# A change to a kernel

A Trainium2 kernel in raw Bass. Each change is traced through the code before it is run; then its result is given, and at the end why.

## The inputs

From the reference program:

~~~python
D_MODEL = 1024
BATCH = 1
SEQ = 256
DEPTH = 2
EPS = 1e-6
HEAD_DIM = 64
ROPE_THETA = 10000.0
BLOCK = 128
SWA_HEADS = 8
SWA_KV_HEADS = 2
SWA_WINDOW = BLOCK
DSA_HEADS = 8
DSA_KV_HEADS = 2
IDX_HEADS = 4
IDX_DIM = 64
DSA_TOPK = 256
RET_HEADS = 4
RET_KEY_DIM = 64
RET_VAL_DIM = 128
RET_CHUNK = 128
POOL_WINDOWS = (2, 4, 8, 16)
POOL_GROUP_DIM = 128
N_BRANCH = 4
BRANCH_WIDTH = 512
MEM_LEN = 256
X_HEADS = 4
X_HEAD_DIM = D_MODEL // X_HEADS
D_FF = (7 * D_MODEL) // 2
N_EXPERTS = 8
TOP_K = 2
IN_SIZES = (
    SWA_HEADS * HEAD_DIM, SWA_KV_HEADS * HEAD_DIM, SWA_KV_HEADS * HEAD_DIM,
    DSA_HEADS * HEAD_DIM, DSA_KV_HEADS * HEAD_DIM, DSA_KV_HEADS * HEAD_DIM,
    IDX_HEADS * IDX_DIM, IDX_DIM, IDX_HEADS,
    RET_HEADS * RET_KEY_DIM, RET_HEADS * RET_KEY_DIM, RET_HEADS * RET_VAL_DIM, RET_HEADS * RET_VAL_DIM,
    len(POOL_WINDOWS) * POOL_GROUP_DIM,
    N_BRANCH * D_MODEL,
)
D_IN = sum(IN_SIZES)
kernel_name = "hybrid_gated_parallel_mixer_block"
def setup_inputs(seed: int = 0) -> dict:
    key = jax.random.key(seed)
    ks = jax.random.split(key, 24)
    f32 = jnp.float32
    n_dense = (DEPTH + 1) // 2
    n_moe = DEPTH // 2
    n_pool = len(POOL_WINDOWS)
    xw = X_HEADS * X_HEAD_DIM
    def dense(k, shape, fan_in):
        return jax.random.normal(k, shape, f32) * (fan_in ** -0.5)
    def gain(k, shape, scale=0.02):
        return 1.0 + scale * jax.random.normal(k, shape, f32)
    return {
        "x": jax.random.normal(ks[0], (BATCH, SEQ, D_MODEL), f32),
        "mem": jax.random.normal(ks[1], (BATCH, MEM_LEN, D_MODEL), f32),
        "positions": jnp.arange(SEQ, dtype=jnp.int32)[None, :]
        + jax.random.randint(ks[2], (BATCH, 1), 0, 1024, dtype=jnp.int32),
        "norm_mix": gain(ks[3], (DEPTH, D_MODEL)),
        "w_in": dense(ks[4], (DEPTH, D_MODEL, D_IN), D_MODEL),
        "attn_sink": 0.5 * jax.random.normal(ks[5], (DEPTH, SWA_HEADS), f32),
        "w_branch": dense(ks[6], (DEPTH, N_BRANCH, BRANCH_WIDTH, D_MODEL), BRANCH_WIDTH),
        "w_out": dense(ks[7], (DEPTH, D_MODEL, D_MODEL), D_MODEL),
        "pool_w": dense(ks[8], (DEPTH, n_pool, POOL_GROUP_DIM, POOL_GROUP_DIM), POOL_GROUP_DIM),
        "pool_scale": gain(ks[9], (DEPTH, n_pool * POOL_GROUP_DIM), 0.1),
        "norm_cross": gain(ks[10], (DEPTH, D_MODEL)),
        "norm_mem": gain(ks[11], (DEPTH, D_MODEL)),
        "w_xq": dense(ks[12], (DEPTH, D_MODEL, xw), D_MODEL),
        "w_xkv": dense(ks[13], (DEPTH, D_MODEL, 2 * xw), D_MODEL),
        "w_xo": dense(ks[14], (DEPTH, xw, D_MODEL), xw),
        "norm_ffn": gain(ks[15], (DEPTH, D_MODEL)),
        "dense_w_gu": dense(ks[16], (n_dense, D_MODEL, 2 * D_FF), D_MODEL),
        "dense_w_down": dense(ks[17], (n_dense, D_FF, D_MODEL), D_FF),
        "router_w": dense(ks[18], (n_moe, D_MODEL, N_EXPERTS), D_MODEL),
        "moe_w_gu": dense(ks[19], (n_moe, N_EXPERTS, D_MODEL, 2 * D_FF), D_MODEL),
        "moe_w_down": dense(ks[20], (n_moe, N_EXPERTS, D_FF, D_MODEL), D_FF),
        "norm_final": gain(ks[21], (D_MODEL,)),
    }
def setup_inputs(seed=0):
    import zlib
    import numpy as np
    out = dict(_drawn_inputs(seed))
    spreads = {}
    factors = {'attn_sink': 4.372, 'norm_cross': 2.667, 'norm_final': 2.747}
    for name, (base, spread) in spreads.items():
        noise = np.random.default_rng([zlib.crc32(name.encode()), seed]).standard_normal(out[name].shape)
        drawn = base * np.exp(spread * noise) if base else spread * noise
        out[name] = __import__('jax').numpy.asarray(drawn.astype(out[name].dtype))
    for name, factor in factors.items():
        out[name] = (out[name] * factor).astype(out[name].dtype)
    return out
~~~

## The kernel

This version passes the check below. Parts that the changes do not touch are left out, as marked.

~~~python
import math
from contextlib import ExitStack
import numpy as np
import concourse.bass as bass
from concourse import mybir
F32 = mybir.dt.float32
F32R = mybir.dt.float32r
I32 = mybir.dt.int32
U32 = mybir.dt.uint32
ALU = mybir.AluOpType
ACT = mybir.ActivationFunctionType
AX = mybir.AxisListType
P = 128
# ... lines 14 to 31 left out
SPLIT_SLOTS = 3
UNIT = 512
# ... lines 34 to 42 left out
        for half in range(2):
# ... lines 44 to 54 left out
        self.sem, self.steps = sem, list(steps)
    def at(self, turn, step):
        return turn * len(self.steps) + (self.steps.index(step) + 1)
# ... lines 58 to 70 left out
def build(nc, x_in, mem_in, positions, norm_mix, w_in, attn_sink, w_branch, w_out, pool_w, pool_scale,
          norm_cross, norm_mem, w_xq, w_xkv, w_xo, norm_ffn, dense_w_gu, dense_w_down, router_w,
          moe_w_gu, moe_w_down, norm_final, out):
    DEPTH, D = norm_mix.shape
    T = x_in.shape[1]
    NT = T // P
    KD = D // P
    E, F = moe_w_down.shape[1], moe_w_down.shape[2]
    UNITS = F // UNIT
# ... lines 80 to 82 left out
    CH = {c.name: c for c in CHUNKS}
# ... lines 84 to 86 left out
    assert MIX_BLOCKS % CYCLE == 0 and FFN_BLOCKS % CYCLE == 0 and CYCLE == 2 * RAW_SLOTS == 2 * SPLIT_SLOTS
# ... lines 88 to 92 left out
    with ctx:
        def sb(name, shape, dt=F32):
            return ctx.enter_context(nc.sbuf_tensor(name, shape, dt))
        def sem(name):
            return ctx.enter_context(nc.semaphore(name))
# ... lines 98 to 103 left out
        w_hi = sb("w_hi", [P, SPLIT_SLOTS, 4, UNIT], F32R)
        w_lo = sb("w_lo", [P, SPLIT_SLOTS, 4, UNIT], F32R)
# ... lines 106 to 132 left out
        zeros = sb("zeros", [P, P], F32R)
# ... lines 134 to 136 left out
        pos_f = sb("pos_f", [P, NT])
# ... lines 138 to 180 left out
        y_sb = view(flat_heads, 2048, D)
        pick = view(flat_heads, 3072, NT, P)
        wpick = view(flat_heads, 3328, NT, P)
        wpick_t = view(flat_heads, 3584, NT, P)
# ... lines 185 to 203 left out
        bank = [ctx.enter_context(nc.psum_tensor(f"bank{i}", [P, 512], F32)) for i in range(8)]
        def acc(c, t):
            return bank[2 * c.parity + t]
        def small(name):
            return bank[4 + small_bank[name]]
# ... lines 209 to 217 left out
        block_used = sem("block_used")
# ... lines 219 to 261 left out
        y_copied = Signal(sem("y_copied"), ["y"])
        pick_ready = Signal(sem("pick_ready"), ["pick", "weighted"])
        gather_full = Signal(sem("gather_full"), ["low", "high"])
        gather_hi = Signal(sem("gather_hi"), ["low", "high"])
        gather_lo = Signal(sem("gather_lo"), ["low", "high"])
        picks_full = Signal(sem("picks_full"), ["picks"])
        picks_copied = Signal(sem("picks_copied"), ["picks"])
        scatter_full = Signal(sem("scatter_full"), ["t0", "t1"])
        scatter_added = Signal(sem("scatter_added"), ["t0", "t1"])
        route_full = sem("route_full")
        route_dve = sem("route_dve")
        route_act = sem("route_act")
        routed = sem("routed")
        N_SMALL_LOADS = 10
        LAYER_6, MIX_6, FFN_6 = LAYER_BLOCKS // CYCLE, MIX_BLOCKS // CYCLE, FFN_BLOCKS // CYCLE
        def number(b):
            return b[0] * CYCLE + b[1]
        def slot(b):
            return b[1] % RAW_SLOTS
# ... lines 281 to 286 left out
        def plus(b, k):
            return (b[0], b[1] + k)
        def chunk_block(layer, c, i):
            return (layer * LAYER_6, c.first_block + i)
        def gu_block(base, u):
            return (base, 0) if isinstance(u, int) and u == 0 else (base + (u - 1), 4)
        def down_block(base, u):
            return (base, FFN_BLOCKS - 2) if isinstance(u, int) and u == UNITS - 1 else (base + (u + 1), 2)
        DENSE_BASE = MIX_6
        EXPERTS_BASE = LAYER_6 + MIX_6
        def job_base(j):
            return j * FFN_6 + EXPERTS_BASE
        def chunk_source(name, i, layer):
# ... lines 300 to 319 left out
            if name.startswith("gate"):
                branch, half = "ABCD".index(name[4]), int(name[5])
                return w1(w_in, 3908 + branch * 1024 + half * 512, 512)
            if name.startswith("up"):
                branch, half = "ABCD".index(name[2]), int(name[3])
                return w_branch[bass.ds(layer, 1), branch, :, half * 512:(half + 1) * 512].rearrange(
# ... lines 326 to 332 left out
        def down_source(w, e, unit, half):
            return w[bass.ds(e, 1), bass.ds(unit * UNIT, UNIT), half * 512:(half + 1) * 512].rearrange(
# ... lines 335 to 346 left out
        def used_at(b):
            return number(b) + (1 + SPLIT_SLOTS)
        def chunk_at(layer, name):
            return used_at((layer * LAYER_6, CH[name].last_block))
# ... lines 351 to 355 left out
        def _(sp):
# ... lines 357 to 368 left out
            start(sink_sb[:, :, :], attn_sink.rearrange("(a l) h -> a l h", a=1).broadcast_to([P, DEPTH, 8]))
            start(pw[:, :, :], pool_w[0].rearrange("g c d -> c g d"), pool_w_landed)
            def load_block(b, src, width=UNIT, alone=False):
                sp.wait_ge(lo_done, number(b) + 1)
# ... lines 373 to 375 left out
            def load_first_expert_block(b, src):
                if expert_slot(b) < RAW_SLOTS:
                    sp.wait_ge(lo_done, number(b) + 1)
# ... lines 379 to 381 left out
            def load_expert_block(b, src):
                sp.wait_ge(lo_done, number(b) + (1 + RAW_SLOTS - EXPERT_SLOTS))
                sp.dma_start(expert_raw[expert_slot(b)], src).then_inc(expert_landed[expert_slot(b)], 16)
            def load_gu(w, e, u, base, load):
                for j in range(4):
                    load(plus(gu_block(base, u), j), gu_source(w, e, u, j // 2, j % 2))
            def load_down(w, e, u, base, load):
                for j in range(2):
                    load(plus(down_block(base, u), j), down_source(w, e, u, j))
            def load_ffn(w_gu, w_down, e, base, load):
                load_gu(w_gu, e, 0, base, load)
                with sp.Fori(1, UNITS) as u:
                    load_gu(w_gu, e, u, base, load)
                    load_down(w_down, e, u - 1, base, load)
                load_down(w_down, e, UNITS - 1, base, load)
            with sp.Fori(0, DEPTH) as layer:
# ... lines 398 to 408 left out
                with sp.Else():
                    load_gu(moe_w_gu[0], 0, 0, job_base(0), load_first_expert_block)
                    for j in range(4):
                        b = plus(gu_block(job_base(0), 1), j)
                        (load_first_expert_block if j < 2 else load_expert_block)(b, gu_source(moe_w_gu[0], 0, 1, j // 2, j % 2))
                    load_down(moe_w_down[0], 0, 0, job_base(0), load_expert_block)
                    with sp.Fori(2, UNITS) as u:
                        load_gu(moe_w_gu[0], 0, u, job_base(0), load_expert_block)
                        load_down(moe_w_down[0], 0, u - 1, job_base(0), load_expert_block)
                    load_down(moe_w_down[0], 0, UNITS - 1, job_base(0), load_expert_block)
                    with sp.Fori(1, E) as e:
                        load_ffn(moe_w_gu[0], moe_w_down[0], e, job_base(e), load_expert_block)
# ... lines 421 to 423 left out
            with sp.If(n_more > 0):
                with sp.Fori(0, n_more) as k:
                    e = sp.value_load(route_i[0:1, bass.ds(k, 1)], min_val=0, max_val=E - 1)
                    load_ffn(moe_w_gu[0], moe_w_down[0], e, job_base(k + E), load_expert_block)
            sp.nop()
            sp.dma_start(final_gain, norm_final.rearrange("(a d) -> a d", a=1).broadcast_to([P, D])).then_inc(final_landed, 16)
# ... lines 430 to 434 left out
        def _(gp):
# ... lines 436 to 447 left out
            step(gp.memset(f32_of(zeros[:, :]), 0.0))
            step(gp.iota(work[:, :].bitcast(I32), pattern=[[1, T]], base=0, channel_multiplier=-1))
            settle()
            step(gp.affine_select(out=ident[:, :], in_=ident[:, :], compare_op=ALU.not_equal, fill=1.0, base=0,
                                  pattern=[[-1, P]], channel_multiplier=1))
            settle()
            gp.affine_select(out=triu[:, :], in_=ones[:, :], compare_op=ALU.is_gt, fill=0.0, base=0,
# ... lines 455 to 469 left out
            for g in range(4):
                for m, n in ((pool_m0, 144), (pool_m1, P)):
                    step(gp.affine_select(out=m[:, g, :], in_=m[:, g, :], compare_op=ALU.is_ge, fill=0.0,
                                          base=2 ** (g + 1) - 1, pattern=[[-1, n]], channel_multiplier=1))
# ... lines 474 to 494 left out
            def added(layer, name, t, out, a, b):
                gp.tensor_tensor(out, a, b, ALU.add).then_inc(rope_add.sem, 1)
# ... lines 497 to 514 left out
        def _(act):
            def hi(b, width=UNIT):
                act.wait_ge(raw_landed[slot(b)], landed_at(b))
                act.wait_ge(block_used, number(b) + 1)
                act.activation(w_hi[:, slot(b), :, 0:width], raw[:, slot(b), :, 0:width], ACT.Copy).then_inc(hi_done, 1)
            def expert_hi(b):
                act.wait_ge(expert_landed[expert_slot(b)], expert_landed_at(b))
                act.wait_ge(block_used, number(b) + 1)
                act.activation(w_hi[:, slot(b), :, :], expert_raw[expert_slot(b)], ACT.Copy).then_inc(hi_done, 1)
# ... lines 524 to 528 left out
            def norm(turn, sig, dve_sig, pre, src, dst):
# ... lines 530 to 534 left out
                act.activation(dst[:, 0, :], src[:, 0, :], ACT.Copy, scale=rs[:, 0:1]).then_inc(sig.sem, 1)
# ... lines 536 to 538 left out
            act.activation(rw_hi[:, :, :], rw[:, :, :], ACT.Copy).then_inc(setup_split, 1)
# ... lines 540 to 547 left out
            def split_scaled(layer, name, dst, pairs):
                act.wait_ge(small_full.sem, small_full.at(layer, name))
                for i, (k, col) in enumerate(pairs):
                    ins = act.activation(dst[:, 0, k, :], small(name)[:, i * T:(i + 1) * T], ACT.Copy, scale=gn[:, col:col + 1])
                ins.then_inc(act_hi.sem, 1)
            def split_rows(layer, name, dst, t):
                act.wait_ge(small_full.sem, small_full.at(layer, name))
                act.activation(dst[:, :, t * P:(t + 1) * P],
                                         small(name)[:, :].rearrange("p (k n) -> p k n", k=4), ACT.Copy).then_inc(act_hi.sem, 1)
            def split_pair(layer, name, dst, q):
                act.wait_ge(small_full.sem, small_full.at(layer, name))
                act.activation(dst[:, 0, 2 * q:2 * q + 2, :],
                                         small(name)[:, :].rearrange("p (k n) -> p k n", k=2), ACT.Copy).then_inc(act_hi.sem, 1)
            def copy_small(layer, name, dst, n):
                act.wait_ge(small_full.sem, small_full.at(layer, name))
                src = small(name)[:, 0:n * P].rearrange("p (k n) -> p k n", k=n)
                act.activation(dst, src, ACT.Copy).then_inc(bank_sem(name), 1)
            def evac_copy(layer, c, dst, func=ACT.Copy):
                act.wait_ge(block_used, chunk_at(layer, c.name))
# ... lines 567 to 594 left out
            def cross_exps(layer, t):
# ... lines 596 to 598 left out
                for i in range(2):
                    for j in range(2):
                        h = 2 * i + j
                        ins = act.activation(xs_scores[:, h, :], small(f"xs{t}{i}")[:, j * T:(j + 1) * T],
                                             ACT.Exp, bias=snm[:, h:h + 1], scale=0.0625, accum_out=ssum[:, h:h + 1])
                    ins.then_inc(bank_sem(f"xs{t}{i}"), 1)
# ... lines 605 to 607 left out
            def slot_work(layer, name):
                if name == "pu":
                    evac_copy(layer, CH[name], pu_rv)
                elif name == "idx":
                    for i in range(2):
                        act.wait_ge(small_full.sem, small_full.at(layer, f"pool{i}"))
                        (act.activation(pooled_t[:, 2 * i:2 * i + 2, :],
                                               small(f"pool{i}")[:, :].rearrange("p (g n) -> p g n", g=2), ACT.Copy)).then_inc(bank_sem(f"pool{i}"), 1)
# ... lines 616 to 679 left out
                elif name == "upB1":
                    for q in range(4):
                        split_pair(layer, f"m{q}", stat0, q)
                    for k in range(KD):
                        ins = act.activation(stat1[:, 0, k, :], memT[:, k, :], ACT.Copy, scale=gn[:, 16 + k:17 + k])
# ... lines 685 to 697 left out
                if name == "xkv2":
                    for q in range(4):
                        act.wait_ge(small_full.sem, small_full.at(layer, f"xq{q}"))
                        (act.activation(qT_x[:, 2 * q:2 * q + 2, :],
                                               small(f"xq{q}")[:, :].rearrange("p (k n) -> p k n", k=2), ACT.Copy)).then_inc(bank_sem(f"xq{q}"), 1)
# ... lines 703 to 708 left out
                    for q in range(4):
                        split_pair(layer, f"xt{q}", stat1, q)
                elif name == "xo1":
                    act.wait_ge(acc_free[1].sem, acc_free[1].at(layer, "xo1"))
# ... lines 713 to 719 stand in the diff
                def silu(u):
                    act.wait_ge(block_used, used_at(plus(gu_block(base, u), 1)))
                    if not (isinstance(u, int) and u == 0):
                        act.wait_ge(s_hid.sem, s_hid.at(first + (u - 1), "hid"))
                    for t in range(tiles):
                        ins = act.activation(silu_g[:, t, :], bank[t][:, :], ACT.Silu)
                    ins.then_inc(s_silu.sem, 1)
                def transposed(u):
                    act.wait_ge(s_tr.sem, s_tr.at(first + u, "tr"))
                    for t in range(tiles):
                        src = bank[(4 if kind == 0 else 2) + t][:, :].rearrange("p (k n) -> p k n", k=4)
                        ins = act.activation(stat1[:, 0, 0:4, t * P:(t + 1) * P], src, ACT.Copy)
                    ins.then_inc(s_hi.sem, 1)
                def body(u, last):
# ... lines 734 to 760 stand in the diff
                    for k in range(4):
                        col = 24 + 4 * i + k
# ... lines 763 to 768 stand in the diff
            with act.Fori(0, DEPTH) as layer:
                hi_chunk(layer, CHUNKS[0])
                act.wait_ge(layer_consts.sem, layer_consts.at(layer, "sinks"))
                act.wait_ge(setup_full, 5)
# ... lines 773 to 778 left out
                    slot_work(layer, c.name)
                with act.If(layer == 0):
                    feed_forward(DENSE_BASE, 0, 0)
                with act.Else():
# ... lines 783 to 799 stand in the diff
        def _(dve):
            def lo(b, width=UNIT):
                dve.wait_ge(hi_done, number(b) + 1)
                dve.tensor_tensor(w_lo[:, slot(b), :, 0:width], raw[:, slot(b), :, 0:width],
                                  f32_of(w_hi[:, slot(b), :, 0:width]), ALU.subtract).then_inc(lo_done, 1)
            def expert_lo(b):
                dve.wait_ge(hi_done, number(b) + 1)
# ... lines 807 to 827 left out
            link(dve.tensor_copy(pos_f[:, :], pos_i[:, :]))
            for t in range(NT):
                link(dve.tensor_scalar(ang[:, t, :], inv_freq, pos_f[:, t:t + 1], None, ALU.mult))
            link(dve.tensor_scalar(turns_i, ang, 1.0 / TWO_PI, None, ALU.mult))
            link(dve.tensor_copy(turns_f, turns_i))
            link(dve.scalar_tensor_tensor(out=red, in0=turns_f, scalar=-PI2_A, in1=ang, op0=ALU.mult, op1=ALU.add))
            link(dve.scalar_tensor_tensor(out=red, in0=turns_f, scalar=-PI2_B, in1=red, op0=ALU.mult, op1=ALU.add))
            link(dve.scalar_tensor_tensor(out=red, in0=turns_f, scalar=-PI2_C, in1=red, op0=ALU.mult, op1=ALU.add))
            def wrap(r):
                for op, edge, by in ((ALU.is_gt, math.pi, -TWO_PI), (ALU.is_lt, -math.pi, TWO_PI)):
                    link(dve.tensor_scalar(over, r, edge, by, op, ALU.mult))
                    link(dve.tensor_tensor(r, r, over, ALU.add))
                link(dve.tensor_scalar(r, r, 3.1415925, -3.1415925, ALU.min, ALU.max))
            link(dve.tensor_scalar(red2, red, math.pi / 2, None, ALU.add))
# ... lines 842 to 845 left out
            dve.tensor_copy(gains[:, :], bank[0][:, 0:72]).then_inc(setup_free, 1)
# ... lines 847 to 853 left out
            for q in range(4):
                dve.wait_ge(setup_full, q + 2)
                dve.tensor_copy(memT[:, 2 * q:2 * q + 2, :],
                                bank[4 + q][:, :].rearrange("p (k n) -> p k n", k=2)).then_inc(setup_free, 1)
# ... lines 858 to 879 left out
            def rotate(layer, name):
                c = CH[name]
                dve.wait_ge(block_used, chunk_at(layer, name))
                for t in range(NT):
# ... lines 884 to 888 left out
                    for dst_at, src_at, h in parts:
# ... lines 890 to 892 left out
                        dve.tensor_tensor(r2[:, :, 0, :], v[:, :, 1, :], nsin1[:, t:t + 1, :].broadcast_to([P, h, 32]),
                                          ALU.mult)
                        dve.tensor_tensor(r2[:, :, 1, :], v[:, :, 0, :], sin1[:, t:t + 1, :].broadcast_to([P, h, 32]),
                                          ALU.mult)
                        ins = dve.tensor_tensor(r1, src[:, src_at:src_at + h * 64].rearrange("p (h d) -> p h d", h=h),
                                                cos2[:, t:t + 1, :].broadcast_to([P, h, 64]), ALU.mult)
# ... lines 899 to 908 left out
            def select(layer, t):
# ... lines 910 to 914 left out
                for h in range(4):
                    if h == 0:
                        ins = dve.tensor_scalar(w, relu_sb[:, 0, 0:nk], iw[:, t, 0:1], None, ALU.mult)
                    else:
                        ins = dve.scalar_tensor_tensor(out=w, in0=relu_sb[:, h, 0:nk], scalar=iw[:, t, h:h + 1], in1=w,
                                                       op0=ALU.mult, op1=ALU.add)
                    ins.then_inc(weigh.sem, 1)
                    dve.wait_ge(weigh.sem, weigh.at(layer, f"{t} head{h}"))
                dve.tensor_tensor(w, w, causal, ALU.add).then_inc(rank.sem, 1)
# ... lines 924 to 937 left out
                dve.tensor_tensor(m, m, causal, ALU.add).then_inc(rank.sem, 1)
            def soft_start(layer, g):
# ... lines 940 to 952 left out
                for i in range(banks):
                    name = f"s_{g}_{i}"
                    dve.wait_ge(small_full.sem, small_full.at(layer, name))
                    (dve.tensor_tensor(scores[:, i * hn:(i + 1) * hn, 0:nk],
                                              small(name)[:, :].rearrange("p (h n) -> p h n", h=hn),
                                              mask.rearrange("p (a n) -> p a n", a=1).broadcast_to([P, hn, nk]),
                                              ALU.add)).then_inc(bank_sem(name), 1)
# ... lines 960 to 971 left out
            def soft_end(layer, g):
                sig = soft_dve[g]
                if g[0] == "a":
                    dve.wait_ge(soft_act[g].sem, soft_act[g].at(layer, "sink exp"))
                    dve.tensor_tensor(ssum[:, :], ssum[:, :], ses[:, :], ALU.add).then_inc(sig.sem, 1)
# ... lines 977 to 980 left out
            def soft_out(layer, g):
# ... lines 982 to 987 left out
                (dve.tensor_tensor(heads(dst, 8), heads(small(name)[:, :], 8),
                                          sinv[:, :].rearrange("p (h a) -> p h a", a=1).broadcast_to([P, 8, 64]),
                                          ALU.mult)).then_inc(bank_sem(name), 1)
            def gated(layer, name):
                branch, half, c = name[2], int(name[3]), CH[name]
                cols = slice(half * 512, (half + 1) * 512)
                dve.wait_ge(acc_free[CH[f"gate{branch}{half}"].parity].sem, acc_free[CH[f"gate{branch}{half}"].parity].at(layer, f"gate{branch}{half}"))
                dve.wait_ge(block_used, chunk_at(layer, name))
# ... lines 996 to 1000 left out
                if branch != "D":
                    dve.tensor_tensor(merged[:, :, cols], merged[:, :, cols], gate[:, :, :], ALU.add).then_inc(up_added.sem, 1)
            def residual(layer, name):
                c, half = CH[name], int(name[-1])
                dve.wait_ge(block_used, chunk_at(layer, name))
                for t in range(NT):
                    xs = x[:, t, half * 512:(half + 1) * 512]
                    ins = dve.tensor_tensor(xs, xs, acc(c, t)[:, :], ALU.add)
                ins.then_inc(acc_free[c.parity].sem, 1)
            def cross_start(layer, t):
                for i in range(2):
                    dve.wait_ge(small_full.sem, small_full.at(layer, f"xs{t}{i}"))
                    ins = dve.tensor_reduce(smx[:, 2 * i:2 * i + 2],
                                            small(f"xs{t}{i}")[:, :].rearrange("p (h n) -> p h n", h=2), AX.X, ALU.max)
# ... lines 1015 to 1017 left out
            def cross_inv(layer, t):
                dve.wait_ge(bank_sem(f"xs{t}1"), emptied_at(layer, f"xs{t}1"))
                dve.reciprocal(sinv[:, 4 * t:4 * t + 4], ssum[:, 0:4]).then_inc(xsoft_dve.sem, 1)
            def cross_out(layer, t):
                dve.wait_ge(xsoft_dve.sem, xsoft_dve.at(layer, f"inv{t}"))
                for i in range(2):
                    name = f"xo{t}{i}"
                    dve.wait_ge(small_full.sem, small_full.at(layer, name))
                    (dve.tensor_tensor(
                        tok[:, t, i * 512:(i + 1) * 512].rearrange("p (h n) -> p h n", h=2),
                        small(name)[:, :].rearrange("p (h n) -> p h n", h=2),
                        sinv[:, 4 * t + 2 * i:4 * t + 2 * i + 2].rearrange("p (h a) -> p h a", a=1).broadcast_to([P, 2, T]),
                        ALU.mult)).then_inc(bank_sem(name), 1)
            def slot_work(layer, name):
# ... lines 1032 to 1118 left out
                        split_pair(layer, f"xt{q}", stat1, q)
                elif name in ("xo0", "xo1"):
                    residual(layer, name)
                    if name == "xo1":
                        dve.wait_ge(acc_free[CH[name].parity].sem, acc_free[CH[name].parity].at(layer, name))
# ... lines 1124 to 1130 stand in the diff
                def hidden(u):
                    dve.wait_ge(s_silu.sem, s_silu.at(first + u, "silu"))
                    dve.wait_ge(block_used, used_at(plus(gu_block(base, u), 3)))
                    if not (isinstance(u, int) and u == 0):
                        dve.wait_ge(s_tr.sem, s_tr.at(first + (u - 1), "tr"))
                    for t in range(tiles):
                        ins = dve.tensor_tensor(hid[:, t, :], bank[tiles + t][:, :], silu_g[:, t, :], ALU.mult)
                    ins.then_inc(s_hid.sem, 1)
                def transposed(u):
                    dve.wait_ge(s_hi.sem, s_hi.at(first + u, "hi"))
                    for t in range(tiles):
                        cols = slice(t * P, (t + 1) * P)
                        src = bank[(4 if kind == 0 else 2) + t][:, :].rearrange("p (k n) -> p k n", k=4)
                        ins = dve.tensor_tensor(stat1[:, 1, 0:4, cols], src, f32_of(stat1[:, 0, 0:4, cols]), ALU.subtract)
                    ins.then_inc(s_lo.sem, 1)
                def add_half(u, half):
                    if kind:
                        return
                    dve.wait_ge(block_used, used_at(plus(down_block(base, u), half)))
                    for t in range(NT):
                        xs = x[:, t, half * 512:(half + 1) * 512]
                        ins = dve.tensor_tensor(xs, xs, bank[(6 if half == 0 else 4) + t][:, :], ALU.add)
                    ins.then_inc(ffn_acc.sem, 1)
                def body(u, last):
                    gu, dn = gu_block(base, u), down_block(base, u - 1)
# ... lines 1156 to 1163 stand in the diff
                    if not last:
# ... lines 1165 to 1183 stand in the diff
                ins.then_inc(pick_ready.sem, 1)
                for t in range(NT):
                    ins = dve.tensor_scalar(wpick[:, t, :], slots_iota[:, :], slot_of[:, t, bass.ds(j, 1)],
                                            gate_of[:, t, bass.ds(j, 1)], ALU.is_equal, ALU.mult)
                ins.then_inc(pick_ready.sem, 1)
            def gathered(j):
                for i, step in enumerate(("low", "high")):
                    dve.wait_ge(gather_hi.sem, gather_hi.at(j, step))
                    for k in range(4):
                        kt = 4 * i + k
                        ins = dve.scalar_tensor_tensor(out=stat0[:, 1, kt, 0:P], in0=bank[4 + i][:, k * P:(k + 1) * P],
                                                       scalar=gn[:, 24 + kt:25 + kt], in1=f32_of(stat0[:, 0, kt, 0:P]),
                                                       op0=ALU.mult, op1=ALU.subtract)
                    ins.then_inc(gather_lo.sem, 1)
            def route():
# ... lines 1199 to 1208 left out
                step(dve.tensor_copy(logits, bank[0][:, 0:16].rearrange("p (t e) -> p t e", t=NT)))
# ... lines 1210 to 1216 left out
                step(dve.tensor_scalar(w1c, rt_exp, 1.0, None, ALU.add))
                step(dve.reciprocal(w1c, w1c))
                step(dve.tensor_tensor(w2c, w1c, rt_exp, ALU.mult))
                for t in range(NT):
# ... lines 1221 to 1224 left out
                    step(dve.scalar_tensor_tensor(out=gates[:, t, :], in0=one2[:, t, :], scalar=w2c[:, t:t + 1],
                                                  in1=gates[:, t, :], op0=ALU.mult, op1=ALU.add))
                step(dve.tensor_tensor(member, one1, one2, ALU.add))
                assert made[0] == ROUTE_MEMBER, made
                dve.wait_ge(route_full, 2)
                step(dve.tensor_scalar(places, member, -NO_SLOT, NO_SLOT, ALU.mult, ALU.add))
                step(dve.tensor_tensor(places, places, bank[1][:, 0:16].rearrange("p (t e) -> p t e", t=NT), ALU.add))
# ... lines 1232 to 1235 left out
                step(dve.tensor_copy(count, bank[1][:, 16:24]))
                step(dve.tensor_scalar(over_e, count, float(P), None, ALU.is_gt))
                step(dve.tensor_copy(incl[:, 0:1], over_e[:, 0:1]))
                for e in range(1, 8):
                    step(dve.tensor_tensor(incl[:, e:e + 1], incl[:, e - 1:e], over_e[:, e:e + 1], ALU.add))
                step(dve.tensor_tensor(before, incl, over_e, ALU.subtract))
                for k in range(3):
# ... lines 1243 to 1246 left out
                    step(dve.tensor_scalar(none_k[:, k:k + 1], cnt_k[:, k:k + 1], -NO_SLOT, NO_SLOT, ALU.mult, ALU.add))
                    for t in range(NT):
                        step(dve.scalar_tensor_tensor(out=junk[:, t, :], in0=places[:, t, :], scalar=-float(P), in1=sel,
                                                      op0=ALU.add, op1=ALU.mult, accum_out=s_k[:, k, t:t + 1]))
                        step(dve.tensor_tensor(slot_of[:, t, E + k:E + k + 1], s_k[:, k, t:t + 1], none_k[:, k:k + 1], ALU.add))
# ... lines 1252 to 1256 left out
            with dve.Fori(0, DEPTH) as layer:
# ... lines 1258 to 1263 left out
                        lo_chunk(layer, after)
                    slot_work(layer, c.name)
                with dve.If(layer == 0):
                    feed_forward(DENSE_BASE, 0, 0)
                    take_layer_constants(1)
# ... lines 1269 to 1291 stand in the diff
            dve.wait_ge(final_landed, 16)
            for t, s in ((0, ends_act), (1, ends_dve)):
                dve.wait_ge(s.sem, s.at(1, "scaled"))
                dve.tensor_tensor(tok[:, t, :], tok[:, t, :], final_gain, ALU.mult).then_inc(final_rows, 1)
        @block.tensor
        def _(pe):
# ... lines 1298 to 1303 left out
            def consume(b, stationary, k0, dsts, n, first, last):
                pe.wait_ge(lo_done, number(b) + (1 + RAW_SLOTS))
                for t, dst in enumerate(dsts):
                    for kt in range(4):
                        ins = product(dst[:, 0:n], stationary, k0 + kt, slice(t * P, (t + 1) * P), b, kt, n,
                                      first and kt == 0, last and kt == 3)
                ins.then_inc(block_used, 1)
# ... lines 1311 to 1374 left out
            def cross_scores(layer, t):
                for i in range(2):
                    b = opened(layer, f"xs{t}{i}")
# ... lines 1378 to 1382 left out
            def cross_probs(layer, t):
                for i in range(2):
                    pe.wait_ge(bank_sem(f"xs{t}{i}"), emptied_at(layer, f"xs{t}{i}"))
# ... lines 1386 to 1536 left out
            def ready(layer, name):
                if name == "upD0":
                    pe.wait_ge(bank_sem("pooly1"), emptied_at(layer, "pooly1"))
                elif name == "upC0":
                    pe.wait_ge(bank_sem("tC1"), emptied_at(layer, "tC1"))
                elif name == "upA0":
# ... lines 1543 to 1549 stand in the diff
                    if not (isinstance(u, int) and u == 0):
                        pe.wait_ge((s_hid if which else s_silu).sem, (s_hid if which else s_silu).at(first + (u - 1), "hid" if which else "silu"))
                    gu = gu_block(base, u)
                    for i in range(2):
                        consume(plus(gu, 2 * which + i), stat0, 4 * i, [bank[tiles * which + t] for t in range(tiles)],
                                UNIT, i == 0, i == 1)
                def turn_hidden(u):
                    pe.wait_ge(s_hid.sem, s_hid.at(first + u, "hid"))
                    for t in range(tiles):
                        for k in range(4):
                            ins = pe.transpose(bank[(4 if kind == 0 else 2) + t][:, k * P:(k + 1) * P],
                                               hid[:, t, k * P:(k + 1) * P], ident[:, :])
                    ins.then_inc(s_tr.sem, 1)
                def down(u, guard):
                    pe.wait_ge(s_lo.sem, s_lo.at(first + u, "lo"))
                    dn = down_block(base, u)
                    for half in range(2):
                        if kind == 0:
                            if guard:
                                pe.wait_ge(ffn_acc.sem, ffn_acc.at(u - 1, f"half{half}"))
                            dsts = [bank[(6 if half == 0 else 4) + t] for t in range(NT)]
                            consume(plus(dn, half), stat1, 0, dsts, UNIT, True, True)
# ... lines 1572 to 1586 stand in the diff
                    up_half(u, 0)
                    if kind == 0:
                        pe.wait_ge(ffn_acc.sem, ffn_acc.at(u - 2, "half1"))
                    turn_hidden(u - 1)
                    up_half(u, 1)
                    down(u - 1, True)
# ... lines 1593 to 1599 stand in the diff
                    for k in range(4):
                        kt = 4 * i + k
                        for t in range(NT):
                            ins = pe.matmul(bank[4 + i][:, k * P:(k + 1) * P], tok[:, t, kt * P:(kt + 1) * P],
                                            pick[:, t, :], start=(t == 0), stop=(t == NT - 1))
                    ins.then_inc(gather_full.sem, 1)
            def turn_picks(j):
                pe.wait_ge(pick_ready.sem, pick_ready.at(j, "weighted"))
                for t in range(NT):
                    ins = pe.transpose(bank[3][:, t * P:(t + 1) * P], wpick[:, t, :], ident[:, :])
                ins.then_inc(picks_full.sem, 1)
            def scatter(j):
                pe.wait_ge(y_copied.sem, y_copied.at(j, "y"))
# ... lines 1613 to 1619 stand in the diff
            pe.wait_ge(inputs_landed, 16 * N_SMALL_LOADS)
            pe.wait_ge(consts_ready, 1)
            pe.transpose(bank[0][:, 0:72], gain_rows[0:72, :], ident[0:72, 0:72]).then_inc(setup_full, 1)
            pe.wait_ge(ends_act.sem, ends_act.at(0, "scaled"))
            pe.wait_ge(ends_dve.sem, ends_dve.at(0, "scaled"))
            for q in range(4):
                for i in range(4):
                    ins = pe.transpose(bank[4 + q][:, i * P:(i + 1) * P],
# ... lines 1628 to 1631 left out
            with pe.Fori(0, DEPTH) as layer:
# ... lines 1633 to 1641 left out
                with pe.If(layer == 0):
                    feed_forward(DENSE_BASE, 0, 0)
                with pe.Else():
                    for t in range(NT):
                        for k in range(KD):
                            tile = slice(t * P, (t + 1) * P)
                            dst = bank[0][:, 8 * t:8 * t + 8]
# ... lines 1649 to 1651 left out
                    ins.then_inc(route_full, 1)
                    pe.wait_ge(route_dve, ROUTE_MEMBER)
                    member = rt_area[:, 96:112].rearrange("p (t e) -> p t e", t=NT)
                    pe.matmul(bank[1][:, 0:8], triu[:, :], member[:, 0, :], start=True, stop=True)
                    pe.matmul(bank[1][:, 8:16], triu[:, :], member[:, 1, :], start=True, stop=False)
# ... lines 1657 to 1675 stand in the diff
        "moe_w_gu", "moe_w_down", "norm_final"]
def kernel(**inputs):
    import numpy as _np
    import concourse.bacc as _bacc
# ... lines 1680 to 1683 left out
    for name in _INS:
        a = _np.ascontiguousarray(inputs[name])
        arrays[f"in_{name}"] = a
        args.append(nc.dram_tensor(f"in_{name}", a.shape, _mybir.dt.from_np(a.dtype), kind="ExternalInput").ap())
    args.append(nc.dram_tensor("out_0", inputs["x"].shape, _mybir.dt.float32, kind="ExternalOutput").ap())
# ... lines 1689 to 1691 left out
~~~

## The check

Each version is built for the chip and then run in the instruction-level simulator with its race detector on. The run must end, and the outputs must be finite and agree with the reference within bounds. A version can fail by a data race, a semaphore race, a deadlock, NaN or inf, wrong values, a read of memory that it has not written, or a refusal by the build. The simulator fills memory that was never written with NaN and refuses most reads of bytes that still belong to an earlier tile.

## Change 1, to the kernel above

~~~diff
--- before.py
+++ after.py
@@ -713,7 +713,7 @@
                     norm(layer, norm_act, norm_dve, "ffn ", x, tok)
                     for q in range(4):
                         split_scaled(layer, f"f{q}", stat0, [(2 * q, 24 + 2 * q), (2 * q + 1, 25 + 2 * q)])
-            def feed_forward(base, first, kind):
+            def feed_forward(base, first, kind, job=None):
                 tiles = NT if kind == 0 else 1
                 s_tr, s_silu, s_hid, s_hi = ffn_tr[kind], ffn_silu[kind], ffn_hid[kind], ffn_hi[kind]
                 high = expert_hi if kind else hi
@@ -734,27 +734,32 @@
                     gu, dn = gu_block(base, u), down_block(base, u - 1)
                     high(plus(gu, 1))
                     high(plus(gu, 2))
+                    high(plus(gu, 3))
                     transposed(u - 1)
+                    high(dn)
                     silu(u)
-                    high(plus(gu, 3))
-                    high(dn)
                     high(plus(dn, 1))
                     if not last:
                         high(gu_block(base, u + 1))
                 gu = gu_block(base, 0)
-                for j in range(3):
+                high(gu)
+                if kind:
+                    rows_out(job)
+                for j in (1, 2):
                     high(plus(gu, j))
+                high(plus(gu, 3))
                 silu(0)
-                high(plus(gu, 3))
                 high(plus(gu, 4))
                 body(1, False)
+                if kind:
+                    picks(job)
                 with act.Fori(2, UNITS - 1) as u:
                     body(u, False)
                 body(UNITS - 1, True)
                 dn = down_block(base, UNITS - 1)
                 high(dn)
+                high(plus(dn, 1))
                 transposed(UNITS - 1)
-                high(plus(dn, 1))
             def gathered(j):
                 for i, step in enumerate(("low", "high")):
                     act.wait_ge(gather_full.sem, gather_full.at(j, step))
@@ -763,6 +768,11 @@
                         ins = act.activation(stat0[:, 0, 4 * i + k, 0:P], bank[4 + i][:, k * P:(k + 1) * P], ACT.Copy,
                                              scale=gn[:, col:col + 1])
                     ins.then_inc(gather_hi.sem, 1)
+            def rows_out(j):
+                act.wait_ge(block_used, number((job_base(j), 0)) + SPLIT_SLOTS)
+                for i in range(2):
+                    ins = act.activation(y_sb[:, i * 512:(i + 1) * 512], bank[6 + i][:, :], ACT.Copy)
+                ins.then_inc(y_copied.sem, 1)
             def picks(j):
                 act.wait_ge(picks_full.sem, picks_full.at(j, "picks"))
                 act.activation(wpick_t, bank[3][:, 0:T].rearrange("p (t n) -> p t n", t=NT), ACT.Copy).then_inc(picks_copied.sem, 1)
@@ -783,17 +793,12 @@
                     act.wait_ge(route_dve, ROUTE_DIFF)
                     act.activation(rt_exp, rt_diff, ACT.Exp).then_inc(route_act, 1)
                     gathered(0)
-                    picks(0)
                     act.wait_ge(routed, 1)
                     n_jobs = act.value_load(route_i[0:1, 3:4], min_val=0, max_val=3) + E
                     with act.Fori(0, n_jobs) as j:
-                        feed_forward(job_base(j), j * UNITS, 1)
-                        act.wait_ge(block_used, used_at(plus(down_block(job_base(j), UNITS - 1), 1)))
-                        for i in range(2):
-                            ins = act.activation(y_sb[:, i * 512:(i + 1) * 512], bank[6 + i][:, :], ACT.Copy)
-                        ins.then_inc(y_copied.sem, 1)
+                        feed_forward(job_base(j), j * UNITS, 1, j)
                         gathered(j + 1)
-                        picks(j + 1)
+                    rows_out(n_jobs)
                 act.nop()
             norm(1, ends_act, ends_dve, "", x, tok)
         @block.vector
@@ -1124,7 +1129,7 @@
                         norm(layer, norm_dve, norm_act, "ffn ", x, tok)
                         for q in range(4):
                             split_scaled(layer, f"f{q}", stat0, [(2 * q, 24 + 2 * q), (2 * q + 1, 25 + 2 * q)])
-            def feed_forward(base, first, kind):
+            def feed_forward(base, first, kind, job=None):
                 tiles = NT if kind == 0 else 1
                 s_tr, s_silu, s_hid, s_hi, s_lo = (s[kind] for s in (ffn_tr, ffn_silu, ffn_hid, ffn_hi, ffn_lo))
                 low = expert_lo if kind else lo
@@ -1156,8 +1161,8 @@
                     hidden(u - 1)
                     low(plus(gu, 1))
                     low(plus(gu, 2))
+                    low(plus(gu, 3))
                     transposed(u - 1)
-                    low(plus(gu, 3))
                     low(dn)
                     low(plus(dn, 1))
                     add_half(u - 1, 0)
@@ -1165,19 +1170,33 @@
                         low(gu_block(base, u + 1))
                     add_half(u - 1, 1)
                 gu = gu_block(base, 0)
-                for j in range(5):
+                for j in range(3):
+                    low(plus(gu, j))
+                if kind:
+                    scattered(job)
+                for j in (3, 4):
                     low(plus(gu, j))
                 body(1, False)
+                if kind:
+                    dve.wait_ge(picks_full.sem, picks_full.at(job, "picks"))
+                    pick_slots(job + 1)
                 with dve.Fori(2, UNITS - 1) as u:
                     body(u, False)
                 body(UNITS - 1, True)
                 dn = down_block(base, UNITS - 1)
                 hidden(UNITS - 1)
                 low(dn)
+                low(plus(dn, 1))
                 transposed(UNITS - 1)
-                low(plus(dn, 1))
                 add_half(UNITS - 1, 0)
                 add_half(UNITS - 1, 1)
+            def scattered(j):
+                for t in range(NT):
+                    dve.wait_ge(scatter_full.sem, scatter_full.at(j, f"t{t}"))
+                    for half in range(2):
+                        xs = x[:, t, half * 512:(half + 1) * 512]
+                        ins = dve.tensor_tensor(xs, xs, bank[(4 if t == 0 else 2) + half][:, :], ALU.add)
+                    ins.then_inc(scatter_added.sem, 1)
             def pick_slots(j):
                 for t in range(NT):
                     ins = dve.tensor_scalar(pick[:, t, :], slots_iota[:, :], slot_of[:, t, bass.ds(j, 1)], None, ALU.is_equal)
@@ -1269,23 +1288,16 @@
                     dve.wait_ge(ffn_acc.sem, ffn_acc.at(UNITS - 1, "half1"))
                 with dve.Else():
                     route()
+                    dve.memset(wpick_t, 0.0).then_inc(picks_copied.sem, 1)
                     pick_slots(0)
                     gathered(0)
                     dve.wait_ge(routed, 1)
                     n_jobs = dve.value_load(route_i[0:1, 3:4], min_val=0, max_val=3) + E
                     with dve.Fori(0, n_jobs) as j:
-                        feed_forward(job_base(j), j * UNITS, 1)
-                        dve.wait_ge(gather_full.sem, gather_full.at(j, "high"))
-                        dve.wait_ge(picks_full.sem, picks_full.at(j, "picks"))
-                        pick_slots(j + 1)
+                        feed_forward(job_base(j), j * UNITS, 1, j)
                         gathered(j + 1)
-                        for t in range(NT):
-                            dve.wait_ge(scatter_full.sem, scatter_full.at(j, f"t{t}"))
-                            for half in range(2):
-                                xs = x[:, t, half * 512:(half + 1) * 512]
-                                ins = dve.tensor_tensor(xs, xs, bank[2 * t + half][:, :], ALU.add)
-                            ins.then_inc(scatter_added.sem, 1)
-                    dve.wait_ge(scatter_added.sem, scatter_added.at(n_jobs - 1, "t1"))
+                    scattered(n_jobs)
+                    dve.wait_ge(scatter_added.sem, scatter_added.at(n_jobs, "t1"))
                     dve.memset(pos_f[:, :], 0.0)
                 dve.nop()
             norm(1, ends_dve, ends_act, "", x, tok)
@@ -1543,7 +1555,7 @@
                     pe.wait_ge(bank_sem("tA1"), emptied_at(layer, "tA1"))
                 elif name == "upB0":
                     pe.wait_ge(bank_sem("tB1"), emptied_at(layer, "tB1"))
-            def feed_forward(base, first, kind):
+            def feed_forward(base, first, kind, job=None):
                 tiles = NT if kind == 0 else 1
                 s_tr, s_silu, s_hid, s_lo = (s[kind] for s in (ffn_tr, ffn_silu, ffn_hid, ffn_lo))
                 def up_half(u, which):
@@ -1572,15 +1584,17 @@
                         else:
                             consume(plus(dn, half), stat1, 0, [bank[6 + half]], UNIT, False,
                                     isinstance(u, int) and u == UNITS - 1)
-                if kind:
-                    for half in range(2):
-                        pe.matmul(bank[6 + half][:, :], zeros[:, :],
-                                  zeros[:, :].rearrange("p (a n) -> p a n", a=1).broadcast_to([P, 4, P]),
-                                  start=True, stop=False)
                 up_half(0, 0)
                 up_half(0, 1)
+                if kind:
+                    scatter(job)
+                    open_sums()
                 up_half(1, 0)
+                if kind:
+                    pe.wait_ge(scatter_added.sem, scatter_added.at(job, "t1"))
                 turn_hidden(0)
+                if kind:
+                    turn_picks(job)
                 up_half(1, 1)
                 down(0, False)
                 with pe.Fori(2, UNITS) as u:
@@ -1593,7 +1607,14 @@
                 if kind == 0:
                     pe.wait_ge(ffn_acc.sem, ffn_acc.at(UNITS - 2, "half1"))
                 turn_hidden(UNITS - 1)
+                if kind:
+                    gather(job + 1)
                 down(UNITS - 1, True)
+            def open_sums(closed=False):
+                for half in range(2):
+                    pe.matmul(bank[6 + half][:, :], zeros[:, :],
+                              zeros[:, :].rearrange("p (a n) -> p a n", a=1).broadcast_to([P, 4, P]),
+                              start=True, stop=closed)
             def gather(j):
                 pe.wait_ge(pick_ready.sem, pick_ready.at(j, "pick"))
                 for i, step in enumerate(("low", "high")):
@@ -1613,7 +1634,7 @@
                 pe.wait_ge(picks_copied.sem, picks_copied.at(j, "picks"))
                 for t in range(NT):
                     for half in range(2):
-                        ins = pe.matmul(bank[2 * t + half][:, :], wpick_t[:, t, :], y_sb[:, half * 512:(half + 1) * 512],
+                        ins = pe.matmul(bank[(4 if t == 0 else 2) + half][:, :], wpick_t[:, t, :], y_sb[:, half * 512:(half + 1) * 512],
                                         start=True, stop=True)
                     ins.then_inc(scatter_full.sem, 1)
             pe.sem_inc(block_used, SPLIT_SLOTS)
@@ -1657,19 +1678,15 @@
                     pe.matmul(bank[1][:, 8:16], ones[:, :], member[:, 0, :], start=False, stop=True)
                     pe.matmul(bank[1][:, 16:24], ones[:, :], member[:, 0, :], start=True, stop=False)
                     pe.matmul(bank[1][:, 16:24], ones[:, :], member[:, 1, :], start=False, stop=True).then_inc(route_full, 1)
+                    open_sums(closed=True)
                     gather(0)
-                    turn_picks(0)
-                    pe.wait_ge(gather_lo.sem, gather_lo.at(0, "high"))
                     pe.wait_ge(routed, 1)
                     n_jobs = pe.value_load(route_i[0:1, 3:4], min_val=0, max_val=3) + E
                     with pe.Fori(0, n_jobs) as j:
-                        feed_forward(job_base(j), j * UNITS, 1)
-                        gather(j + 1)
-                        scatter(j)
-                        for t in range(NT):
-                            pe.wait_ge(scatter_added.sem, scatter_added.at(j, f"t{t}"))
-                        turn_picks(j + 1)
-                        pe.wait_ge(gather_lo.sem, gather_lo.at(j + 1, "high"))
+                        pe.wait_ge(gather_lo.sem, gather_lo.at(j, "high"))
+                        feed_forward(job_base(j), j * UNITS, 1, j)
+                    pe.wait_ge(gather_lo.sem, gather_lo.at(n_jobs, "high"))
+                    scatter(n_jobs)
                 pe.nop()
 _INS = ["x", "mem", "positions", "norm_mix", "w_in", "attn_sink", "w_branch", "w_out", "pool_w", "pool_scale",
         "norm_cross", "norm_mem", "w_xq", "w_xkv", "w_xo", "norm_ffn", "dense_w_gu", "dense_w_down", "router_w",
~~~

### Trace

Step 1, the hunks in order.
- ACT `feed_forward` gains `job`. In `body`, `high(plus(gu, 3))` moves ahead of `transposed(u - 1)` and `high(dn)` moves ahead of `silu(u)`. In the prologue, gu+3 moves ahead of `silu(0)`, `rows_out(job)` follows `high(gu)`, and `picks(job)` follows `body(1)`. In the tail, dn+1 moves ahead of `transposed`.
- ACT gets `rows_out`: it waits on `block_used`, copies banks 6 and 7 to `y_sb`, and increments `y_copied`. The layer loop drops `picks(0)`, `picks(j + 1)` and the inline copy, and adds `rows_out(n_jobs)`.
- DVE: in `body`, low gu+3 moves ahead of `transposed`. The prologue is split into `range(3)`, `scattered(job)`, then `(3, 4)`. `pick_slots(job + 1)` follows `body(1)`, and dn+1 moves in the tail. `scattered` reads banks 4, 5 (t0) and 2, 3 (t1). A memset of `wpick_t` increments `picks_copied`, and the final wait changes.
- PE: `open_sums` becomes a function. `scatter(job)` and `open_sums()` follow `up_half(0, 1)`, a `scatter_added` wait precedes `turn_hidden(0)`, and `turn_picks(job)` follows it. `gather(job + 1)` sits before the last down. The scatter banks change, and the job loop is reduced.

Step 2, sizes. F = 3584 and UNIT = 512, so UNITS = 7. SPLIT_SLOTS is 3, and `CYCLE == 2 * RAW_SLOTS == 2 * SPLIT_SLOTS` gives RAW_SLOTS = 3 and CYCLE = 6. For u ≥ 1, gu is 6(u-1)+4, so gu+2 is 6u, gu+3 is 6u+1, dn is 6u+2, dn+1 is 6u+3, and the next gu is 6u+4. `block_used` starts at 3 through `pe.sem_inc(block_used, SPLIT_SLOTS)`, so `high(b)` needs block b-3 consumed.

Step 3, does the dense layer (kind 0) still progress with the new ACT order? Prologue: high gu+3 needs block 0 consumed, and `silu(0)` needs block 1. PE consumes both in `up_half(0, 0)`. For u = 2, blocks are gu 10, 11, 12, 13 and dn 14, 15. High 13 needs block 10 used, and PE consumes 10 in `up_half(2, 0)` before `turn_hidden(1)`. High 14 needs block 11, the same block that `silu(2)` waits for. High 15 needs 12 and high 16 needs 13, both from `up_half(2, 1)`. DVE low 13 needs only high 13. Tail: dn = 40, and high 41 needs block 38, consumed in `down(5)` before `turn_hidden(6)`. No cycle appears here.

Step 4, does moving `transposed` expose `stat1`? ACT still waits `s_tr.at(first + u, "tr")`. PE issues that transpose after the previous down, and the Trainium skill's TensorE page states that matmuls start and complete in program order. `silu_g` stays under `s_hid.at(first + (u - 1), "hid")`. Both hold.

Step 5, the opening of the MoE layer. `open_sums(closed=True)` writes banks 6 and 7. PE has already waited `route_dve` at ROUTE_MEMBER, and the router's inputs come from the f0..f3 splits that emptied the small banks; part of those waits is left out. `rows_out(0)` reads banks 6 and 7 after `gathered(0)`, whose `gather_full` wait follows the closed sums in PE order. The read therefore sees written zeros.

Step 6, is `wpick_t` written before `scatter(0)` reads it? The memset raises `picks_copied` to 1, and `scatter(0)` waits for `picks_copied.at(0, "picks")` = 1. Later `picks(0)` raises it to 2, which is what `scatter(1)` needs. `picks(0)` overwrites `wpick_t` only after `picks_full` = 1, from `turn_picks(0)`, which stands behind `scatter(0)` on PE. The counts agree. The dtype of `flat_heads` is left out, so the memset's operand type cannot be read off; `wpick_t` is used by `pe.matmul` beside `y_sb`.

Step 7, `rows_out(0)` threshold: `number((job_base(0), 0)) + SPLIT_SLOTS` = B + 3, where B is the number of the job's first block. It is met when every block before B has been used. ACT then raises `y_copied` to 1. This passes.

Step 8, can DVE get through `scattered(0)`? DVE in the prologue:
`for j in range(3): low(plus(gu, j))`, then `scattered(job)`, then `for j in (3, 4): low(plus(gu, j))`.
The lows cover B, B+1 and B+2. The consumer waits `lo_done` ≥ `number(b) + (1 + RAW_SLOTS)`, which is b + 4. The load waits (`number(b) + 1`, and for experts `number(b) + (1 + RAW_SLOTS - EXPERT_SLOTS)`) fit a counter that starts RAW_SLOTS ahead. After the low of B+2, `lo_done` is B + 6.
`scattered(0)` waits `scatter_full.at(0, "t0")` = 0·2 + 1 = 1.

Step 9, who raises `scatter_full` to 1? Only `scatter(job)` on PE. The PE order is `up_half(0, 0)`, `up_half(0, 1)`, then `scatter(job)`. `up_half(0, which)` runs `consume(plus(gu, 2 * which + i), ...)` for i = 0, 1:
- which 0: B needs 4+B and B+1 needs 5+B; both are met.
- which 1: B+2 needs B+6, which is met. B+3 needs B+7, and the counter stands at B+6.
The seventh increment is DVE's `low(plus(gu, 3))`, which sits behind the `scattered(0)` wait on the same in-order engine.

Step 10, could anything else supply either side? `lo_done` gets its block increments from DVE's `lo` and `expert_lo`. If its starting value were larger, the consumer's threshold would pass before the split of its own block in the passing version, which contradicts that version. No `scatter_full` increment comes before job 0, since the MoE layer runs once and no scatter precedes the job loop. ACT is no help either: it can do `high(B+3)` once B is used and `silu(0)` once B+1 is used. High B+4 needs B+1, so it also passes. ACT then stops in `body(1)`: high B+5 needs B+2, which is used, and high B+6 needs B+3. So PE waits for the low of B+3, and DVE waits for PE's scatter. This does not depend on timing.

Step 11, remaining places. The scatter's t0 target, banks 4 and 5, was read by `gathered(0)`, and PE waits `gather_lo.at(j, "high")` first. Its t1 target is banks 2 and 3. With tiles = 1, the up halves use banks 0 and 1, so no overlap arises. The new `scatter_added` wait before `turn_hidden(0)` protects bank 2. `pick_slots(job + 1)` waits `picks_full`, and PE's `turn_picks` follows the earlier gather, so `pick` and `wpick` are free. In every case the run stops before these are reached.

Step 12, weighing. The dense layer and the routing should run. No ordering hole was found in front of the first expert job, apart from lines left out. The circular wait in the first job's prologue is certain on every schedule: PE needs block B+3 split before it scatters, and DVE needs the scatter before it splits B+3. The forecast is a deadlock.

Verdict before the run: it deadlocks (chance of passing: 3 in 100).

### Result

The version deadlocked.

~~~text
DeadlockException: Deadlock detected!
simulate(): machine quiescent with 32 timeline(s) still parked — deadlock:
  core 0 I-2341: parked on SemWait { wait: SyncWait { sync_type: semaphore, id: 117, ant_name: Some("block_used"), wait_mode: sem_ge_reg, wait_value: None, wait_reg: Some("Activation_tmp_2338") }, receive_overhead_ns: 8 }
  core 0 I-4037: parked on SemWait { wait: SyncWait { sync_type: semaphore, id: 177, ant_name: Some("scatter_full"), wait_mode: sem_ge_reg, wait_value: None, wait_reg: Some("DVE_tmp_4034") }, receive_overhead_ns: 7 }
  core 0 I-618: parked on SemWait { wait: SyncWait { sync_type: semaphore, id: 116, ant_name: Some("lo_done"), wait_mode: sem_ge_imm, wait_value: Some(169), wait_reg: None }, receive_overhead_ns: 0 }
  core 0 I-7412: parked on SemWait { wait: SyncWait { sync_type: semaphore, id: 116, ant_name: Some("lo_done"), wait_mode: sem_ge_reg, wait_value: None, wait_reg: Some("PE_tmp_7409") }, receive_overhead_ns: 29 }
[cut]
~~~

## Trying a fix

Steps 9 and 10 hold: DVE is parked on `scatter_full`, PE on `lo_done`, ACT on `block_used`; the engine of the 169 wait is unnamed. The low of gu+3 must precede `scattered(job)`. Dropping `picks(j + 1)` likely also lost ACT's order before the final `norm`; a `scatter_added` wait restores it.

~~~diff
--- before.py
+++ after.py
@@ -800,4 +800,5 @@
                         gathered(j + 1)
                     rows_out(n_jobs)
+                    act.wait_ge(scatter_added.sem, scatter_added.at(n_jobs, "t1"))
                 act.nop()
             norm(1, ends_act, ends_dve, "", x, tok)
@@ -1171,10 +1172,9 @@
                     add_half(u - 1, 1)
                 gu = gu_block(base, 0)
-                for j in range(3):
+                for j in range(4):
                     low(plus(gu, j))
                 if kind:
                     scattered(job)
-                for j in (3, 4):
-                    low(plus(gu, j))
+                low(plus(gu, 4))
                 body(1, False)
                 if kind:
~~~

With four lows ahead of `scattered(job)`, `lo_done` reaches the B+7 that block B+3 needs; ACT can split B+3 once PE has used B, so PE reaches `scatter(job)`. Low B+4 is first needed by `up_half(1, 0)`, after the scatter. The added ACT wait is met by DVE's last `scattered(n_jobs)` and orders ACT's reads of `x`. Left-out `norm` lines and buffer placements, which the deadlock may have hidden, remain the main risk. Chance of passing: 84 in 100.

The patched version passed the check.

The pass confirms that the first job's circular wait is gone. It does not prove that the ACT wait is needed, since no run without it reached that place; that hunk rests partly on left-out lines of `norm`. The patched version was not run on a chip. The patch cures the fault and keeps the moved work. It gives up nothing that could have run, since PE scatters only after it has consumed gu+3, which needs that block's low.

## Why change 1 failed

The deciding rule comes from the code: when two in-order engines each stand at a wait whose missing increment lies behind the other's wait, no schedule frees them. Before the change, DVE's adds of the scattered rows stood after `feed_forward` in the job loop, so every low that PE needed to reach `scatter(j)` came first. A chip would be harmed: the same waits cannot be met there, so the kernel would hang (not run).

The trace in hindsight. The forecast was right, and by the real cause. Steps 8 and 9 decided it. One slip stands in step 9, "The seventh increment": the `lo_done` value B + 7 is reached by the job's fourth increment, and the threshold itself is right. Step 10's prediction that ACT stops at `high` of B+6 agrees with ACT's park on `block_used`, though no register value is printed. Steps 5 and 6 rested partly on left-out lines. The patched version's pass fits their conclusions.

Step 11 did not follow the moved waits as far as the last `norm` on ACT. Before the change, PE waited for `scatter_added` before `turn_picks(j + 1)`, and ACT's `picks(j + 1)` waited for that transpose, so ACT stood behind DVE's final adds. The failing version prints no such wait after `rows_out(n_jobs)`. The patched version adds one there, separate from the deadlock; the failing run stopped before that place.

To carry over. When a wait on another engine's result is inserted into a prologue that also feeds that engine, count the increments issued before the wait against everything the other engine must consume before it can produce that result.
